# A change to a kernel

A Trainium2 kernel in raw Bass. Each change is traced through the code before it is run; then its result is given, and at the end why.

## The inputs

From the reference program:

~~~python
D_MODEL = 2048
BATCH = 1
SEQ = 256
DEPTH = 2
D_MIX = D_MODEL
HEAD_DIM = 128
N_HEADS_A = 8
N_HEADS_B = 8
D_A = N_HEADS_A * HEAD_DIM
D_B = N_HEADS_B * HEAD_DIM
IDX_HEADS = 16
IDX_DIM = 64
TOPK_MAX = 256
Q_BLOCK = 128
RET_CHUNK = 128
N_BUCKETS = 32
MAX_EXACT = 16
MAX_DISTANCE = 128
ROPE_BASE = 10000.0
EPS = 1e-6
IN_SIZES = (D_A, HEAD_DIM, HEAD_DIM, D_A, IDX_HEADS * IDX_DIM, IDX_DIM, IDX_HEADS, D_B, D_B, D_B, D_B)
N_IN = 2 * D_A + 2 * HEAD_DIM + IDX_HEADS * IDX_DIM + IDX_DIM + IDX_HEADS + 4 * D_B
DEPTH_2 = 1
PLE_DIM = 256
D_CONV = D_MODEL // 2
CONV_K = 3
D_REC = D_MODEL // 2
HG_HEAD_DIM = 128
HG_HEADS = D_REC // HG_HEAD_DIM
HG_VDIM = D_REC // HG_HEADS
CHUNK = 64
LB_FLOOR = 1e-30
IN_SPLITS = [D_CONV, D_CONV, D_CONV, D_CONV,
             D_REC, D_REC, D_REC, D_REC,
             D_MODEL, D_MODEL]
IN_COLS = sum(IN_SPLITS)
_drawn_inputs = setup_inputs
def setup_inputs(seed=0):
    out = dict(first_inputs(seed))
    for name, value in second_inputs(seed + 1).items():
        if name != "x":
            out[name + "_2"] = value
    return out
def setup_inputs(seed=0):
    import zlib
    import numpy as np
    out = dict(_drawn_inputs(seed))
    spreads = {}
    factors = {'q_norm_gain': 8.0,
     'k_norm_gain': 8.0,
     'ret_norm_gain': 4.968,
     'norm_mix_g_2': 4.236,
     'hg_norm_g_2': 64.0,
     'ple_norm_g_2': 64.0,
     'final_norm_g_2': 7.743,
     'p_2': 8.0,
     'w_ple_gate_2': 8.0,
     'w_ple_proj_2': 8.0}
    for name, (base, spread) in spreads.items():
        noise = np.random.default_rng([zlib.crc32(name.encode()), seed]).standard_normal(out[name].shape)
        drawn = base * np.exp(spread * noise) if base else spread * noise
        out[name] = __import__('jax').numpy.asarray(drawn.astype(out[name].dtype))
    for name, factor in factors.items():
        out[name] = (out[name] * factor).astype(out[name].dtype)
    return out
~~~

## The kernel

This version passes the check below. Parts that the changes do not touch are left out, as marked.

~~~python
from contextlib import ExitStack, contextmanager
import math
import numpy as np
import concourse.bass as bass
from concourse import mybir
F32 = mybir.dt.float32
F32R = mybir.dt.float32r
BF16 = mybir.dt.bfloat16
I32 = mybir.dt.int32
U8 = mybir.dt.uint8
ALU = mybir.AluOpType
ACT = mybir.ActivationFunctionType
AX = mybir.AxisListType.X
ds = bass.ds
P = 128
D = 2048
S = 256
M = S // P
KT = D // P
DEPTH = 2
HD = 128
NH = 8
# ... lines 23 to 29 left out
CH = 512
# ... lines 31 to 33 left out
GA = VA + HD
# ... lines 35 to 39 left out
VB = KB + DA
GB = VB + DA
N_IN = GB + DA
NCH = N_IN // CH
TAIL = N_IN - NCH * CH
IN2 = 6 * D
C_ID = 0
# ... lines 47 to 51 left out
C_EPS = C_NB + 1
C_HPI = C_EPS + 1
C_PW = C_HPI + 1
C_N = C_PW + 2
# ... lines 56 to 61 left out
NV2 = _at
LEVELS = 7
KPG = P // NB
# ... lines 65 to 71 stand in the diff
TURNS = [{x: x for x in range(8)}, {p + 1: p for p in range(8)}]
LAYER = NCH + 1 + 4 + 4
def constants():
# ... lines 75 to 97 left out
class Seen:
    def __init__(self, eng, sem, start=0):
        self.eng, self.sem, self.n, self.i, self.per, self.base = eng, sem, start, None, 0, 0
    def next(self, more=1):
        self.n += more
        return self.n + self.base if self.i is None else self.i * self.per + (self.base + self.n)
    def skip(self, n):
        self.n += n
    def ahead(self, n):
        v = self.next(n)
        self.n -= n
        return v
# ... lines 110 to 118 left out
def bc(ap, n):
    return ap.unsqueeze(len(ap.shape)).broadcast_to([*ap.shape, n])
def build(nc, x, c, positions, rel_bias, norm_gain, w_mod, b_mod, w_in, q_norm_gain, k_norm_gain, ret_norm_gain,
# ... lines 122 to 124 left out
    with ctx:
        def sb(name, shape, dt=F32):
            return ctx.enter_context(nc.sbuf_tensor(name, shape, dt))
        def sem(name):
            return ctx.enter_context(nc.semaphore(name))
        xres = sb("xres", [P, M, D])
        ht_hi = sb("ht_hi", [P, KT, S], F32R)
        ht_lo = sb("ht_lo", [P, KT, S], F32R)
        proj = sb("proj", [P, M, 8192])
        raw = sb("raw", [P, RAW, 4, CH])
        w_hi = sb("w_hi", [P, SPL, 2, CH], F32R)
        w_lo = sb("w_lo", [P, SPL, 2, CH], F32R)
        scr = sb("scr", [P, 6144])
        kst = sb("kst", [P, C_N])
# ... lines 139 to 144 left out
        xn = sb("xn", [P, 2, M, P])
        ktile = proj[:, 0, N_IN:N_IN + S]
        mb = proj[:, 1, N_IN:N_IN + 384]
        st = sb("st", [P, 64])
# ... lines 149 to 151 left out
        ident = kst[:, C_ID:C_ID + P]
        maskt = kst[:, C_MASK:C_MASK + 2 * P]
        eps = kst[:, C_EPS:C_EPS + 1]
        ones = kst[:, C_MASK + P:C_MASK + P + 1]
        ones128 = kst[:, C_MASK + P:C_MASK + 2 * P]
# ... lines 157 to 162 stand in the diff
        bucket = proj[:, 0, 6656:7040]
        bucket_b = proj[:, 0, 5376:5568].bitcast(BF16)
        rel = proj[:, 0, 7040:7424]
# ... lines 166 to 180 left out
        bias = scr[:, 0:3072].rearrange("p (h k) -> p h k", h=NH)
# ... lines 182 to 214 left out
        def of_layer(l):
            return lambda k: (one(acol, l * KT + k), one(modc, l * 48 + k), l == 0)
# ... lines 217 to 220 left out
        acc = ctx.enter_context(nc.psum_tensor("acc", [P, 2, M, CH], F32))
        tps = ctx.enter_context(nc.psum_tensor("tps", [P, 2, CH], F32))
        sps = ctx.enter_context(nc.psum_tensor("sps", [P, 2, CH], F32))
        key_cols = acc[:, 0, :, :]
        bias_cols = [sps[:, :, :].rearrange("p a n -> p (a n)"), acc[:, 1, :, :].rearrange("p a n -> p (a n)")]
        gates = nc.dram_tensor("gates", (DEPTH * KT, P), F32, kind="Internal").ap()
        embedded = nc.dram_tensor("embedded", (S, D), F32, kind="Internal").ap()
        p_in = proj[:, :, 2304:2560]
# ... lines 229 to 234 stand in the diff
        s_vec = sem("s_vec")
        s_pos = sem("s_pos")
        s_rb = sem("s_rb")
# ... lines 238 to 242 left out
        raw_read = sem("raw_read")
        split_used = sem("split_used")
        acc_taken = sem("acc_taken")
# ... lines 246 to 272 left out
        squares_ready = sem("squares_ready")
        row_summed = sem("row_summed")
        root_ready = sem("root_ready")
        rstd_ready = sem("rstd_ready")
        turn_in = sem("turn_in")
# ... lines 278 to 281 left out
        x_ready = sem("x_ready")
# ... lines 283 to 291 left out
        idx_causal = sem("idx_causal")
# ... lines 293 to 306 left out
        ga_ready = sem("ga_ready")
# ... lines 308 to 351 left out
        x_half = sem("x_half")
        formed_a = sem("formed_a")
        formed_d = sem("formed_d")
# ... lines 355 to 360 stand in the diff
        s_out = sem("s_out")
        x_rows = x[0].rearrange("(m p) d -> p m d", p=P)
        out_rows = out[0].rearrange("(m p) d -> p m d", p=P)
# ... lines 364 to 416 left out
        def _(sp):
# ... lines 418 to 430 left out
            def pieces(src, col, n, width=CH, kts=4):
                for j in range(RAW):
                    sp.wait_ge(raw_read, free.next(2))
                    sp.dma_start(raw[:, j, 0:kts, 0:width], src(j, col, width)).then_inc(raw_landed[j], 16)
            with loop(sp, 8, {free: 8}) as i:
                pieces(full(wm[0]), i * CH, CH)
            def land(slot, src, width=CH):
                sp.wait_ge(raw_read, free.next(2))
                sp.dma_start(raw[:, slot, :, 0:width], src).then_inc(raw_landed[slot], 16)
            for l in range(DEPTH):
                for k, g in enumerate(CHUNKS + [NCH] + [0, 1, 2, 3]):
                    rows, mods = PLAN[l][k]
                    w, width = full(wi[l] if k <= NCH else wo[l]), TAIL if g == NCH else CH
                    for j in range(4):
                        land(rows[j], w(j, g * CH, width), width)
                        if 2 * j + 1 in mods:
                            n, q, slot = mods[2 * j + 1]
                            land(slot, full(wm[n // 12])(q, n % 12 * CH, CH))
                if l == 0:
                    for j in range(RAW):
                        sp.wait_ge(raw_read, free.next(2))
                        sp.dma_start(raw[:, j, 0:2, :], wp2[:, :, j * CH:(j + 1) * CH]).then_inc(raw_landed[j], 16)
            for col, n in W2_PARTS:
                with loop(sp, n, {free: 8}) as i:
                    pieces(full(wi2), col + i * CH, CH)
            for pair in CONV_PAIRS:
                for col in pair:
                    pieces(full(wi2), col, CH)
            with loop(sp, 4, {free: 8}) as i:
                pieces(two, i * CH, CH)
            with loop(sp, 4, {free: 8}) as i:
                pieces(full(wo2), i * CH, CH)
# ... lines 463 to 469 stand in the diff
        def _(pe):
            pe.sem_inc(split_used, SPL)
# ... lines 472 to 476 left out
            lo = Seen(pe, raw_read, 8)
            taken = Seen(pe, acc_taken)
            t_in, t_lo = Seen(pe, turn_in), Seen(pe, turn_lo)
# ... lines 480 to 490 stand in the diff
                    layer_pair(x + 2)
                if x < 8:
# ... lines 493 to 503 stand in the diff
                        if turned_x and first and x < 8:
                            t_lo.skip(2)
                            pe.wait_ge(turn_lo, t_lo.ahead(2))
                        if x % group == 0:
                            pe.wait_ge(acc_taken, taken.next())
                        pe.wait_ge(raw_read, lo.next(reads))
                        for u, kt in enumerate(kts):
                            for m in range(M):
                                hi_m, lo_m = (a[:, kt, m * P:(m + 1) * P] for a in (ht_hi, ht_lo))
                                start, stop = x % group == 0 and u == 0, x % group == group - 1 and u == len(kts) - 1
# ... lines 514 to 516 left out
                                mm = pe.matmul(o, lo_m, w_hi[:, slot, u, 0:width], start=False, stop=stop)
                        mm.then_inc(split_used, 1)
# ... lines 519 to 541 left out
            def chunk_halves(n):
                return [(h % SPL, (2 * h, 2 * h + 1)) for h in range(8)] * n
            early = [0]
            def early_pair(p, source, wait):
# ... lines 546 to 548 left out
                for e in range(2):
                    pe.wait_ge(turn_lo, t_lo.ahead(0))
                    for m in range(M):
                        o = e * S + m * P
                        tr = pe.transpose(tps[:, p % 2, o:o + P], source(2 * p + e, m), ident)
# ... lines 554 to 715 left out
            def retention(l, u):
# ... lines 717 to 729 left out
                for b in range(2):
                    h = 2 * p + b
                    if u < 16 and n == 0:
                        pe.wait_ge(rot_done, rd.next())
                        for w, col in enumerate((QB, KB)):
                            for m in range(M):
                                tr = pe.transpose(tps[:, b, w * S + m * P:w * S + (m + 1) * P],
# ... lines 737 to 753 left out
            def output_columns(k, m):
                col = GA + k * HD if k < NH else VB + (k - NH) * HD
# ... lines 756 to 762 left out
            def embedding_turned(t, x, first):
                if x == 11:
                    pe.wait_ge(p_landed, 16)
                    for k in range(2):
                        for m in range(M):
                            o = k * S + m * P
                            tr = pe.transpose(tps[:, 0, o:o + P], p_in[:, m, k * P:(k + 1) * P], ident)
                    tr.then_inc(p_turned, 1)
# ... lines 771 to 778 stand in the diff
                gemm(1, chunk_halves(2), 8, at=(l, 2), side=index_start)
                gemm(1, chunk_halves(2), 8, at=(l, 4), side=index)
                gemm(1, chunk_halves(2), 8, at=(l, 6), side=lambda t, x, first: gate_and_keys(l, x))
                gemm(1, chunk_halves(2), 8, at=(l, 8), side=heads)
                gemm(1, chunk_halves(2), 8, at=(l, 10), side=lambda t, x, first: heads(1 + l, x, False))
                gemm(1, chunk_halves(2), 8, at=(l, 12), side=lambda t, x, first: retention(l, x))
                gemm(1, chunk_halves(1), 8, at=(l, 14), width=TAIL, side=last_retention(l))
                if l == 0:
                    gemm(1, chunk_halves(2), 8, at=(l, 15), ready=early_ready,
# ... lines 788 to 793 left out
            def x_added(p):
                if p in (0, 4, 6):
                    pe.wait_ge(x_ready, 2 + 4 * (DEPTH - 1) + (2 if p == 0 else p // 2 + 1))
# ... lines 797 to 826 left out
            def hgrn(t, x, first):
                g, n, c = 2 * t + x // 8, x % 8, x // 8
                begin = first and x < 8
                if n == 1:
                    pe.wait_ge(hg_in, hin.next())
                    for b in range(2):
                        for m in range(M):
                            tr = pe.transpose(tps[:, 0, b * S + m * P:b * S + (m + 1) * P], xn[:, b, m, :], ident)
# ... lines 835 to 846 left out
            def conv_turn(b, u=True, gate=True):
                pe.wait_ge(cv_in, cin.next())
                pe.wait_ge(cv_y, cy.next())
                for m in range(M):
                    if u:
                        tr = pe.transpose(tps[:, b, m * P:(m + 1) * P], xn[:, b, m, :], ident)
                    if gate:
                        tr = pe.transpose(tps[:, b, S + m * P:S + (m + 1) * P], lgc[:, b, m, :], ident)
# ... lines 855 to 858 left out
            def conv_second(t, x, first):
                if x in (2, 3, 5, 6):
                    conv_turn((2, 3, 5, 6).index(x) % 2, gate=False)
                if 10 <= x < 14:
                    if x == 10:
                        pe.wait_ge(hg_y, 1 + NH)
                    for b in range(2):
                        col = 3072 + (2 * (x - 10) + b) * P
                        pe.wait_ge(cv_y, cy.ahead(1 + b))
                        pe.wait_ge(turn_lo, t_lo.next())
                        for m in range(M):
                            tr = pe.transpose(tps[:, b, m * P:(m + 1) * P], proj[:, m, col:col + P], ident)
                        tr.then_inc(turned, 1)
# ... lines 872 to 876 left out
            def last_gates(t, x, first):
                if first and (x == 1 or x == 3):
                    pe.wait_ge(turn_lo, t_lo.ahead(2))
                    for b in range(2):
                        conv_turn(b, u=False)
# ... lines 882 to 891 left out
            def mixed(p):
                pe.wait_ge(turn_in, t_in.next(2))
            def mixed_columns(k, m):
                return xn[:, k % 2, m, :]
            def x_mixed(p):
                if p in (0, 4, 6):
                    pe.wait_ge(acc_taken, mixed_from + (2 if p == 0 else p // 2 + 1))
            gemm(3, chunk_halves(1), 4, ready=outputs_ready, side=last_gates)
            gemm(1, chunk_halves(1), 4, side=early_side(0, mixed_columns, mixed))
            mixed_from = taken.n + 2
# ... lines 902 to 908 stand in the diff
            act.sem_inc(ret_taken, 2)
            act.dma_start(prow_i, positions.partition_broadcast(P)).then_inc(s_pos, 16)
            for m in range(M):
# ... lines 912 to 916 left out
            act.dma_start(xres[:, :, :], x_rows).then_inc(s_x, 16)
            landed = [Seen(act, s, 16 * 8) for s in raw_landed]
            slot_free = Seen(act, split_used)
            results = Seen(act, split_used, SPL)
            groups = [0]
# ... lines 922 to 926 left out
            def split(turns, nh, group, width=CH, halves=2, evac=None, side=None, side_per=None, at=None,
                      prior=None, flush=True, turning=None, scales=None):
                gb = nh // group
                base = groups[0] % 2
                groups[0] += turns * gb
                def take(g, b):
                    act.wait_ge(split_used, results.next(group))
                    evac(g, b)
                def body(t, first):
                    for x in range(nh):
# ... lines 937 to 959 left out
                        if first and prior and x == 3:
                            last, n = prior
# ... lines 962 to 983 left out
            def layer_pair(p, scales):
                if p % 2:
                    act.wait_ge(formed_d, p // 2 + 1)
                    t_out.skip(2)
                else:
                    act.wait_ge(turned, t_out.next(2))
                    if p >= 2:
                        act.wait_ge(turn_lo, 2 + 2 * KT + 2 * (p - 1))
                    for e in range(2):
                        scale, bias, _ = scales(2 * p + e)
                        r = act.activation(h32[:, p % 2, e, :], tps[:, p % 2, e * S:(e + 1) * S], ACT.Identity,
                                           scale=scale, bias=bias)
                    r.then_inc(formed_a, 1)
                    act.wait_ge(formed_a, p // 2 + 1)
                act.activation(ht_hi[:, 2 * p:2 * p + 2, :], h32[:, p % 2, :, :], ACT.Copy).then_inc(turn_hi, 2)
# ... lines 999 to 1013 left out
            def row_square(m, g, at):
                act.activation(proj[:, m, at + g * CH:at + (g + 1) * CH], xres[:, m, g * CH:(g + 1) * CH], ACT.Square,
                               accum_out=st[:, 56 + 4 * m + g:57 + 4 * m + g]).then_inc(squares_ready, 1)
            def row_squares(g, at):
                for m in range(M):
                    row_square(m, g, at)
# ... lines 1020 to 1034 left out
            def scaled_rows():
                act.wait_ge(rstd_ready, 1)
                for m in range(M):
                    for e in range(2):
                        act.activation(xs[:, m, e * 1024:(e + 1) * 1024], xres[:, m, e * 1024:(e + 1) * 1024], ACT.Copy,
                                       scale=st[:, 22 + m:23 + m]).then_inc(xs_ready, 1)
            for n in range(24):
# ... lines 1042 to 1052 left out
                act.activation(o, key_cols[:, n % 2, :], ACT.Abs, bias=kst[:, C_NB:C_NB + 1]).then_inc(spread_read, 1)
                act.wait_ge(spread_read, n + 1)
                act.activation(o, o, ACT.Relu, bias=ones, scale=-1.0).then_inc(onehot_ready, 1)
                if n == 16 or n == 17:
                    act.wait_ge(onehot_used, 16)
                    act.activation(bias[:, :, (n - 16) * P:(n - 15) * P],
                                   bias_cols[n - 16].rearrange("p (k h) -> p h k", h=NH), ACT.Copy).then_inc(bias_ready, 1)
            act.wait_ge(onehot_used, 24)
            act.activation(bias[:, :, 2 * P:3 * P], bias_cols[0].rearrange("p (k h) -> p h k", h=NH),
                           ACT.Copy).then_inc(bias_ready, 1)
            act.wait_ge(xt_ready, KT // 2)
# ... lines 1064 to 1066 left out
            from_embedding = [0, 0]
            def embedding_tiles(t, x, first):
                if x == 15:
# ... lines 1070 to 1075 stand in the diff
                    act.activation(emb[:, :, g * CH:(g + 1) * CH], acc[:, (from_embedding[1] + g) % 2, :, :], ACT.Copy)\
                       .then_inc(acc_taken, 1)
            gtu, grd, gout = Seen(act, gate_turned), Seen(act, gate_rows), Seen(act, gate_out)
            def scaled_by_row(o, b, func):
                for m in range(M):
                    r = act.activation(o[:, m, :], acc[:, b, m, :], func, scale=st[:, 22 + m:23 + m])
                r.then_inc(acc_taken, 1)
            def row_steps(x, wait, count):
# ... lines 1084 to 1087 left out
                if x == 10:
                    row_root()
                    act.wait_ge(rstd_ready, count)
            def to_proj(width=CH, func=ACT.Copy, base=0, step=CH, rows=False):
                def evac(g, b):
                    if rows:
                        return scaled_by_row(proj[:, :, ds(base + g * step, width)], b, func)
                    act.activation(proj[:, :, ds(base + g * step, width)], acc[:, b, :, 0:width], func)\
                       .then_inc(acc_taken, 1)
                return evac
            for l in range(DEPTH):
                first_acc = 2 + LAYER * l
                def index_keys(t, x, first):
                    if l and x == 4:
                        act.wait_ge(acc_taken, first_acc)
# ... lines 1103 to 1291 left out
            for col, n in W2_PARTS:
# ... lines 1293 to 1296 left out
                if col == GATES:
                    split(n // 2, 16, 8, evac=evac, side=hgrn, side_per={s: 2 for s in (hgt, hgf, hgd1, hgd2, hga, hgo)},
                          prior=prior, flush=False)
                else:
                    split(n // 2, 16, 8, evac=evac, side=first_columns if col == REC else None, prior=prior, flush=False)
                prior = evac, n - 1
# ... lines 1303 to 1318 left out
            def outputs(t, x, first):
# ... lines 1320 to 1322 left out
                if first and x in (2, 3, 6, 7):
                    for k in range(2) if x == 2 else range(2, 4) if x == 3 else range(2 * x - 8, 2 * x - 6):
                        act.wait_ge(cv_y, 2 + (NH if k < 4 else NH - 4 + k + 1))
                        act.activation(ht_hi[:, NH + k, :], yp[:, k, :], ACT.Copy).then_inc(ya_hi, 1)
            def conv_evac(pair):
                def evac(g, b):
                    col = pair[g]
# ... lines 1330 to 1332 left out
            for pair, side in zip(CONV_PAIRS, (hgrn_end, None, conv_first, conv_second)):
                evac = conv_evac(pair)
                split(1, 16, 8, evac=evac, side=side, prior=prior, flush=False)
                prior = evac, 1
                ngroups += 2
            split(3, 8, 4, side=outputs, prior=prior)
            split(1, 8, 4, side=lambda t, x, first: early_tiles(x, 0, False))
            def last_inputs(t, x, first):
                early_tiles(x, None, True)
                if x == 10:
                    act.dma_start(emb_in, embedded.rearrange("(m p) d -> p m d", p=P)).then_inc(emb_landed, 16)
# ... lines 1344 to 1379 stand in the diff
            dve.sem_inc(mod_taken, 1)
            dve.sem_inc(turn_lo, 2)
            dve.sem_inc(dots_used, 2)
# ... lines 1383 to 1391 left out
            results = Seen(dve, split_used, SPL)
            groups = [0]
            t_hi, t_lo = Seen(dve, turn_hi), Seen(dve, turn_lo)
            def split(turns, nh, group, width=CH, halves=2, evac=None, side=None, side_per=None, at=None,
                      turning=None, scales=None, prior=None, prior_at=3, flush=True):
                gb = nh // group
                base = groups[0] % 2
                groups[0] += turns * gb
                def take(g, b):
                    dve.wait_ge(split_used, results.next(group))
                    evac(g, b)
                def body(t, first):
                    for x in range(nh):
# ... lines 1405 to 1426 left out
                        if at and x % 8 in mods:
                            n, q, slot = mods[x % 8]
# ... lines 1429 to 1432 left out
                        if first and prior and x == prior_at:
                            last, n, size = prior
# ... lines 1435 to 1467 left out
            def layer_pair(p, scales):
                if p % 2:
                    dve.wait_ge(turned, 2 + KT + 2 * p + 2)
                    if p >= 2:
                        dve.wait_ge(turn_lo, 2 + 2 * KT + 2 * (p - 1))
                    for e in range(2):
                        scale, bias, _ = scales(2 * p + e)
                        r = dve.tensor_scalar(h32[:, p % 2, e, :], tps[:, p % 2, e * S:(e + 1) * S], scale, bias,
                                              ALU.mult, ALU.add)
                    r.then_inc(formed_d, 1)
                dve.wait_ge(turn_hi, t_hi.next(2))
                t_lo.skip(2)
                dve.tensor_tensor(ht_lo[:, 2 * p:2 * p + 2, :], h32[:, p % 2, :, :], ht_hi[:, 2 * p:2 * p + 2, :].bitcast(F32),
                                  ALU.subtract).then_inc(turn_lo, 2)
# ... lines 1482 to 1545 left out
            root, accs = Seen(dve, root_ready), Seen(dve, acc_taken, 2)
            sqr = Seen(dve, squares_ready)
# ... lines 1548 to 1595 left out
            row_inverse()
            with loop(dve, 3, {m_free: 2, m_sum: 2, own: 16, **{s: 32 for s in m_land}}) as i:
                mod_turn(i + 1)
# ... lines 1599 to 1605 stand in the diff
                dve.wait_ge(mod_taken, mtk.next(12 if l else 8))
                dve.scalar_tensor_tensor(acol[:, l * KT:(l + 1) * KT], modc[:, l * 48 + KT:l * 48 + 2 * KT], 1.0,
                                         v1("norm_gain", l * KT, KT), ALU.add, ALU.mult).then_inc(scale_ready, 1)
                dve.wait_ge(scale_ready, l + 1)
            def gains_of_second(t, x, first):
# ... lines 1611 to 1621 stand in the diff
                        dve.wait_ge(dots_used, du.next())
                        for m in range(M):
                            o = slice(0, P) if m == 0 else slice(P, 384)
                            w = WI + 2 * k + e
                            r = dve.scalar_tensor_tensor(idx[:, o], sps[:, e, o], proj[:, m, w:w + 1], idx[:, o],
                                                         ALU.mult, ALU.add)
                        r.then_inc(dots_used, 1)
                def index(t, x, first):
                    if x == 4:
                        dve.wait_ge(acc_taken, accs.next(3))
# ... lines 1632 to 1643 left out
                def scales(a, z):
                    dve.wait_ge(root_ready, root.next())
                    dve.reciprocal(st[:, 4:22].rearrange("p (m h) -> p m h", m=M)[:, :, a:z],
                                   st[:, 24:42].rearrange("p (m h) -> p m h", m=M)[:, :, a:z]).then_inc(rstd_ready, 1)
# ... lines 1648 to 1697 left out
                def retention(u):
# ... lines 1699 to 1720 left out
                    if u % 4 == 2 and 10 <= u <= 22:
                        dve.wait_ge(ret_root, rrt.next())
                        link(dve.reciprocal(st[:, 4:8], st[:, 0:4]))
                        for n in range(4):
                            col = VB + (2 * (u // 4 - 2) + n // 2) * HD
# ... lines 1726 to 1732 stand in the diff
                    lower_bound()
                split(1, 16, 8, at=(l, 2))
                link(dve.memset(idx, 0.0))
                split(1, 16, 8, at=(l, 4), side=index)
                split(1, 16, 8, at=(l, 6), side=norms_and_selection)
                dve.wait_ge(ga_ready, gar.next())
# ... lines 1739 to 1743 left out
                def rotate(h):
                    if h == 0:
                        dve.wait_ge(acc_taken, 2 + LAYER * l + 11)
# ... lines 1747 to 1753 left out
                    dve.tensor_tensor(x2, t4[2], t4[3], ALU.add).then_inc(rot_done, 1)
# ... lines 1755 to 1760 left out
                    retention(16 + x)
                    early_tiles(x, 0, False, of_outputs(l))
                split(1, 8, 8, at=(l, 14), width=TAIL, side=last_retention)
# ... lines 1764 to 1776 stand in the diff
                    gated(g, b)
                    at = slice(g * CH, (g + 1) * CH)
                    dve.wait_ge(acc_taken, 2 + LAYER - 4)
                    for m, done in enumerate((x_half, x_ready)):
                        y = proj[:, 1, 1024 + m * CH:1024 + (m + 1) * CH]
                        dve.tensor_tensor(xres[:, m, at], xres[:, m, at], y, ALU.add).then_inc(done, 1)
                def embedding_tiles(t, x, first):
                    if x == 15:
                        dve.wait_ge(p_hi, 1)
# ... lines 1786 to 1801 stand in the diff
            hsg, hln, hwr, har, hrt = (Seen(dve, s) for s in (hg_sig, hg_ln, hg_w, hg_a, hg_rstd))
            bsc = hb.rearrange("p (m t) -> p m t", m=M)
            lfs = hs[:, 0:S].rearrange("p (m t) -> p m t", m=M)
# ... lines 1805 to 1936 left out
            def add_x(g, b):
                xs = xres[:, :, ds(g * CH, CH)]
                dve.tensor_tensor(xs, acc[:, b, :, :], xs, ALU.add).then_inc(acc_taken, 1)
# ... lines 1940 to 1944 left out
            def weighted(g):
                dve.wait_ge(acc_taken, accs.next())
                e, xs = (a[:, :, g * CH:(g + 1) * CH] for a in (emb_in, xres))
                link(dve.tensor_tensor(e, e, proj[:, :, g * CH:(g + 1) * CH], ALU.mult))
                dve.tensor_tensor(xs, xs, e, ALU.add).then_inc(x_ready, 1)
# ... lines 1950 to 1954 left out
            def last_rows(t, x, first):
# ... lines 1956 to 1958 left out
            split(1, 16, 8, prior=(add_x, 3, 8), side=gate_columns)
            split(1, 16, 8, side=last_rows)
            at = slice(3 * CH, 4 * CH)
            dve.wait_ge(fin_g, 16)
            for m in range(M):
# ... lines 1964 to 1975 stand in the diff
        def _(pool):
            pool.sem_inc(x_ready, 2)
            pool.wait_ge(s_const, 16)
            pool.tensor_copy(key_pick.rearrange("p (k b) -> p k b", b=NB), bc(ident, NB)).then_inc(pick_ready, 1)
# ... lines 1980 to 1983 left out
            xfree = Seen(pool, turned)
            rstd, accs = Seen(pool, rstd_ready), Seen(pool, acc_taken, 2)
            qnf, lbf = (Seen(pool, s) for s in (qn_turned, logits_ready))
            idr, slr, yr, ybr = Seen(pool, idx_ready), Seen(pool, sel_ready), Seen(pool, y_ready, 2), Seen(pool, yb_ready)
            mbr = Seen(pool, mb_ready)
            ktn = Seen(pool, k_turned)
            def turn(n, make):
                with loop(pool, n, {xfree: 2}) as i:
# ... lines 1992 to 1999 stand in the diff
                for m in range(M):
                    o = t[:, 0:P] if m == 0 else t[:, P:384]
                    pool.affine_select(out=o, in_=o, compare_op=ALU.is_ge, fill=fill, base=m * P,
# ... lines 2003 to 2011 stand in the diff
                    r = pool.tensor_copy(xn[:, 0, :, 64 * e:64 * e + 64], proj[:, :, KI:KI + ID])
                r.then_inc(k_ready, 1)
                pool.wait_ge(idx_ready, idr.next())
                causal(idx, -3e38, idx_causal)
                pool.wait_ge(acc_taken, accs.next(3))
                pool.wait_ge(rstd_ready, rstd.next())
                rs9 = st[:, 4:22].rearrange("p (m h) -> p m h", m=M)
                pool.tensor_tensor(xn[:, 1, :, :], proj[:, :, KA:KA + HD], bc(rs9[:, :, 8], HD), ALU.mult)\
# ... lines 2020 to 2022 left out
                pool.wait_ge(acc_taken, accs.next())
                pool.wait_ge(rstd_ready, rstd.next())
                pool.wait_ge(mb_ready, mbr.next(2))
# ... lines 2026 to 2029 left out
                with loop(pool, 2, {qnf: 4, lbf: 4}) as i:
                    for n in range(4):
                        h, b = i * -4 + (4 + n), n % 2
                        pool.wait_ge(qn_turned, qnf.next())
                        pool.tensor_tensor(xn[:, b, :, :], proj[:, :, ds(i * (-4 * HD) + (QA + (4 + n) * HD), HD)],
                                           rs9[:, :, ds(h, 1)].broadcast_to([P, M, HD]), ALU.mult).then_inc(qn_ready, 1)
                        pool.wait_ge(logits_ready, lbf.next())
                        pool.tensor_tensor(lb_s[:, b, :], bias[:, ds(h, 1), :].rearrange("p a k -> p (a k)"), mb,
                                           ALU.add).then_inc(lb_ready, 1)
                accs.skip(4)
                for p in range(NH // 2):
                    if p == 0 or p == 2:
                        pool.wait_ge(acc_taken, accs.next(1 if p else 3))
                    pool.wait_ge(yb_ready, ybr.next(2))
# ... lines 2044 to 2057 stand in the diff
            accs.skip(12)
            def hgrn_scale():
                pool.wait_ge(hg_ss, hss.next(2))
                link(pool.tensor_tensor(st[:, 2:4], st[:, 0:2], eps.broadcast_to([P, M]), ALU.add))
                pool.tensor_tensor(st[:, 4:6], st[:, 2:4], kst[:, C_PW:C_PW + 2], ALU.pow).then_inc(hg_rstd, 1)
            def hgrn_inputs(g):
                pool.wait_ge(hg_turned, hin.next())
                pool.tensor_copy(xn[:, 0, :, :], proj[:, :, g * HD:(g + 1) * HD])
                pool.tensor_copy(xn[:, 1, :, :], proj[:, :, 1024 + g * HD:1024 + (g + 1) * HD]).then_inc(hg_in, 1)
# ... lines 2067 to 2093 left out
            pool.wait_ge(acc_taken, accs.next(4))
            for k in range(4):
                conv_inputs(k)
            pool.wait_ge(acc_taken, accs.next(2))
            for k in range(4, 8):
                conv_inputs(k, gate=False)
            pool.wait_ge(acc_taken, accs.next(2))
# ... lines 2101 to 2106 left out
            pool.wait_ge(acc_taken, accs.next(4))
            turn(KT // 4, mix(0))
            pool.wait_ge(acc_taken, accs.next(2))
            turn(KT // 8, mix(8 * P))
            pool.wait_ge(acc_taken, accs.next(2))
            turn(KT // 8, mix(12 * P))
            pool.wait_ge(fin_g, 16)
            for g in range(3):
                pool.wait_ge(x_ready, 2 + 8 + g + 1)
                at = slice(g * CH, (g + 1) * CH)
# ... lines 2117 to 2122 stand in the diff
def kernel(**inputs):
    import concourse.bacc as bacc
    from concourse.bass_utils import run_bass_kernel_spmd
# ... lines 2126 to 2135 left out
~~~

## The check

Each version is built for the chip and then run in the instruction-level simulator with its race detector on. The run must end, and the outputs must be finite and agree with the reference within bounds. A version can fail by a data race, a semaphore race, a deadlock, NaN or inf, wrong values, a read of memory that it has not written, or a refusal by the build. The simulator fills memory that was never written with NaN and refuses most reads of bytes that still belong to an earlier tile.

## Change 1, to the kernel above

~~~diff
--- before.py
+++ after.py
@@ -65,7 +65,7 @@
 CHUNKS = [6, 5, 4, 3, 2, 1, 0, 7, 8, 9, 10, 11, 12, 13]
 FULL = (1, 3, 5, 7)
 PIECES = [{1: FULL, 2: FULL, 3: FULL, 4: FULL, 5: FULL, 6: (1, 3), 8: (1, 3, 7), 9: (1, 3, 7), 10: FULL, 11: FULL,
-           15: (1, 3), 16: (1, 3, 7), 17: (1, 3, 7), 18: FULL},
+           13: (3, 7), 15: (1, 3), 16: (1, 3, 7), 17: (1, 3, 7), 18: (1, 3)},
           {1: (3, 7), 2: (1, 3, 7), 3: (1, 3, 7), 4: (1, 5), 5: (1, 5), 6: (1, 3), 8: (1, 3)}]
 RAW = 4
 SPL = 4
@@ -157,6 +157,7 @@
         macc = scr[:, 3072:5120].rearrange("p (b e n) -> p b e n", b=2, e=2)
         macc_h = proj[:, :, 6144:7168].rearrange("p e (b n) -> p b e n", b=2)
         xs = proj[:, :, 0:D]
+        xl = proj[:, :, D:2 * D]
         onehot = proj[:, 0, 5632:6656].rearrange("p (b n) -> p b n", b=2)
         rb_diag = proj[:, 0, 5600:5600 + KPG * NH]
         key_pick = proj[:, 1, 4096:4096 + P * NB // 2].bitcast(BF16)
@@ -229,6 +230,7 @@
         pt_hi, pt_lo = ht_hi[:, 4:6, :], ht_lo[:, 4:6, :]
         emb = proj[:, :, 4096:6144]
         xg = proj[:, :, 2048:2048 + 3 * CH]
+        end_sums = st[:, 44:54].rearrange("p (m g) -> p m g", m=M)
         emb_in = proj[:, 1, 4096:8192].rearrange("p (m n) -> p m n", m=M)
         s_const = sem("s_const")
         s_x = sem("s_x")
@@ -355,6 +357,10 @@
         gate_ready = sem("gate_ready")
         rows_done = [sem(f"rows_done{m}") for m in range(M)]
         x_scaled = sem("x_scaled")
+        rows_scaled = [sem(f"rows_scaled{m}") for m in range(M)]
+        first_rows = sem("first_rows")
+        end_squares = sem("end_squares")
+        end_summed = sem("end_summed")
         emb_out = sem("emb_out")
         emb_landed = sem("emb_landed")
         fin_g = sem("fin_g")
@@ -463,7 +469,7 @@
             with loop(sp, 4, {free: 8}) as i:
                 pieces(full(wg2), i * CH, CH)
             for m in range(M):
-                sp.wait_ge(rows_done[m], 2)
+                sp.wait_ge(rows_done[m], 3)
                 sp.dma_start(out_rows[:, m, :], proj[:, m, 0:D]).then_inc(s_out, 16)
             sp.wait_ge(s_out, 16 * M)
         @block.tensor
@@ -480,11 +486,12 @@
             def layer_pair(p):
                 if p >= 2:
                     pe.wait_ge((formed_a, formed_d)[p % 2], p // 2)
+                for m in range(M):
+                    pe.wait_ge(rows_scaled[m], p // 2 + 1)
                 for e in range(2):
-                    pe.wait_ge(turn_in, t_in.next())
                     for m in range(M):
-                        o = e * S + m * P
-                        tr = pe.transpose(tps[:, p % 2, o:o + P], xn[:, e, m, :], ident)
+                        o, col = e * S + m * P, (2 * p + e) * P
+                        tr = pe.transpose(tps[:, p % 2, o:o + P], xl[:, m, col:col + P], ident)
                     tr.then_inc(turned, 1)
             def layer_ready(x):
                 if x < 6:
@@ -493,11 +500,32 @@
                     t_lo.skip(2)
                     pe.wait_ge(turn_lo, t_lo.ahead(2))
             def gemm(turns, halves, group, width=CH, side=None, side_per=None, at=None,
-                     turned_x=False, ready=None, reads=1):
+                     turned_x=False, ready=None, reads=1, by_rows=False):
                 assert turns == 1 or not at
                 base = taken.n % 2
+                def last_by_rows(n):
+                    buf = (n // group + base) % 2
+                    for m in range(M):
+                        for x, (slot, kts) in enumerate(halves[n:]):
+                            if m == 0:
+                                pe.wait_ge(raw_read, lo.next(reads))
+                            for u, kt in enumerate(kts):
+                                hi_m, lo_m = (a[:, kt, m * P:(m + 1) * P] for a in (ht_hi, ht_lo))
+                                o = acc[:, buf, m, 0:width]
+                                pe.matmul(o, hi_m, w_hi[:, slot, u, 0:width], start=False, stop=False)
+                                pe.matmul(o, hi_m, w_lo[:, slot, u, 0:width], start=False, stop=False)
+                                mm = pe.matmul(o, lo_m, w_hi[:, slot, u, 0:width], start=False,
+                                               stop=x == 3 and u == len(kts) - 1)
+                            if m == 1:
+                                mm.then_inc(split_used, 1)
+                        if m == 0:
+                            mm.then_inc(first_rows, 1)
                 def body(t, first):
                     for x, (slot, kts) in enumerate(halves):
+                        if by_rows and x >= len(halves) - 4:
+                            if x == len(halves) - 4:
+                                last_by_rows(x)
+                            continue
                         buf = (x // group + base) % 2
                         if ready and first:
                             ready(x)
@@ -771,8 +799,8 @@
             def next_layer(t, x, first):
                 if x == 2:
                     pe.wait_ge(mod_taken, m_taken.ahead(1))
-                if x >= 2:
-                    layer_pair(x - 2)
+                    layer_pair(0)
+                    layer_pair(1)
             for l in range(DEPTH):
                 pe.wait_ge(mod_taken, m_taken.ahead(1))
                 gemm(1, chunk_halves(2), 8, at=(l, 0), turned_x=l == 0, ready=layer_ready if l else None)
@@ -902,7 +930,7 @@
             gemm(1, chunk_halves(2), 8, ready=early_ready, side=late_side(mixed_columns, mixed))
             gemm(1, chunk_halves(2), 8, side=early_side(8, x_columns, x_mixed))
             gemm(1, chunk_halves(2), 8, ready=early_ready, side=late_side(x_columns, x_mixed))
-            gemm(1, chunk_halves(2), 8)
+            gemm(1, chunk_halves(2), 8, by_rows=True)
         @block.scalar
         def _(act):
             act.sem_inc(acc_taken, 2)
@@ -1070,6 +1098,12 @@
                     act.wait_ge(p_turned, 1)
                     act.activation(pt_hi, tps[:, 0, :].rearrange("p (k t) -> p k t", t=S), ACT.Copy).then_inc(p_hi, 1)
             def embedding_out(t, x, first):
+                if first and x in (0, 1):
+                    for c in (2 * x, 2 * x + 1):
+                        if c == 0:
+                            act.wait_ge(rstd_ready, 4)
+                        act.activation(xl[:, 0, c * CH:(c + 1) * CH], xres[:, 0, c * CH:(c + 1) * CH], ACT.Copy,
+                                       scale=st[:, 22:23]).then_inc(rows_scaled[0], 1)
                 if first and x in (-1, 0, 1, 4):
                     g = (-1, 0, 1, 4).index(x)
                     act.wait_ge(split_used, from_embedding[0] + g + 1)
@@ -1344,36 +1378,40 @@
                     act.dma_start(proj[:, 0, 4096:6144], final_norm_g_2.partition_broadcast(P)).then_inc(fin_g, 16)
             split(1, 16, 8, side=last_inputs)
             split(1, 16, 8, side=lambda t, x, first: early_tiles(x, 8, False, gains("ple_norm_g_2")))
+            def end_square(m, g):
+                act.activation(proj[:, m, g * CH:(g + 1) * CH], xres[:, m, g * CH:(g + 1) * CH], ACT.Square, scale=D ** -0.5,
+                               accum_out=end_sums[:, m, g:g + 1]).then_inc(end_squares, 1)
             def gate_tiles(t, x, first):
                 early_tiles(x, None, True, gains("ple_norm_g_2"))
                 row_steps(x, lambda g: act.wait_ge(acc_taken, ngroups + 8 + g + 1), 3 * DEPTH + 2)
                 if x == 15:
                     act.wait_ge(x_ready, 2 + 8 + 1)
-                    row_squares(0, 0)
+                    for m in range(M):
+                        act.activation(end_sums[:, m, 4:5], eps, ACT.Copy).then_inc(end_squares, 1)
+                        end_square(m, 0)
             def last_rows(t, x, first):
                 if x == 7 or x == 15:
                     act.wait_ge(x_ready, 2 + 8 + x // 8 + 2)
-                    row_squares(x // 8 + 1, 0)
-            def last_gates(g, b):
-                if g == 0:
-                    gate_last(g, b)
-                else:
                     for m in range(M):
-                        act.activation(proj[:, m, 3 * CH:4 * CH], acc[:, b, m, :], ACT.Sigmoid, scale=st[:, 22 + m:23 + m])\
-                           .then_inc(gate_ready, 1)
+                        end_square(m, x // 8 + 1)
             gate_first, gate_last = (to_proj(func=ACT.Sigmoid, base=a, rows=True) for a in (0, 2 * CH))
             split(1, 16, 8, evac=gate_first, side=gate_tiles, flush=False)
-            split(1, 16, 8, evac=last_gates, side=last_rows, prior=(gate_first, 1))
-            act.activation(st[:, 40:41], eps, ACT.Sqrt)
+            split(1, 16, 8, evac=gate_last, side=last_rows, prior=(gate_first, 1), flush=False)
+            last = (groups[0] - 1) % 2
+            at = slice(3 * CH, 4 * CH)
             for m in range(M):
+                if m == 0:
+                    act.wait_ge(first_rows, 1)
+                else:
+                    act.wait_ge(split_used, results.next(8))
+                act.activation(proj[:, m, at], acc[:, last, m, :], ACT.Sigmoid, scale=st[:, 22 + m:23 + m])\
+                   .then_inc(gate_ready, 1)
                 act.wait_ge(x_half, 2 + m)
-                row_square(m, 3, 0)
-                act.wait_ge(row_summed, rsum.next())
-                act.activation(st[:, 2 + m:3 + m], st[:, m:m + 1], ACT.Sqrt, bias=eps, scale=1.0 / D).then_inc(root_ready, 1)
-            for m in range(M):
-                act.wait_ge(x_scaled, 3)
+                end_square(m, 3)
+                act.wait_ge(x_scaled, 2)
                 act.wait_ge(rstd_ready, 3 * DEPTH + 3 + m)
-                act.activation(proj[:, m, 0:3 * CH], xg[:, m, :], ACT.Copy, scale=st[:, 22 + m:23 + m]).then_inc(rows_done[m], 1)
+                act.activation(proj[:, m, 0:2 * CH], xg[:, m, 0:2 * CH], ACT.Copy, scale=st[:, 22 + m:23 + m])\
+                   .then_inc(rows_done[m], 1)
         @block.vector
         def _(dve):
             dve.sem_inc(raw_read, 8)
@@ -1599,7 +1637,7 @@
             mod_take(7)
             rl, sc, lbr, prb, ho = (Seen(dve, s) for s in (relu_ready, scores_ready, lb_ready, probs_ready, heads_out))
             du, rsr, rtk, rrt = Seen(dve, dots_used, 1), Seen(dve, rs_ready), Seen(dve, ret_taken, 2), Seen(dve, ret_root)
-            gar, xfree, mbr = Seen(dve, ga_ready), Seen(dve, x_ready), Seen(dve, idx_causal)
+            gar, mbr = Seen(dve, ga_ready), Seen(dve, idx_causal)
             mbd = Seen(dve, mb_ready)
             mtk = Seen(dve, mod_taken, 1)
             def gains_of_layer(l):
@@ -1611,11 +1649,21 @@
                 if x == 1:
                     mod_take(19)
                     gains_of_layer(1)
+            def rows_by_scale(c):
+                if c == 0:
+                    dve.wait_ge(rstd_ready, 4)
+                dve.tensor_scalar(xl[:, 1, c * CH:(c + 1) * CH], xres[:, 1, c * CH:(c + 1) * CH], st[:, 23:24], None,
+                                  ALU.mult).then_inc(rows_scaled[1], 1)
+            def layer_rows(t, x, first):
+                if first and x < 2:
+                    rows_by_scale(2 + x)
             gains_of_layer(0)
             for l in range(DEPTH):
                 if l:
                     split(1, 4, 1, halves=1, side=gains_of_second, prior=(last_rows, 3, 8), prior_at=2)
                     row_scale()
+                    rows_by_scale(0)
+                    rows_by_scale(1)
                 def index_sum(k):
                     for e in range(2):
                         dve.wait_ge(relu_ready, rl.next())
@@ -1726,7 +1774,7 @@
                             r = dve.tensor_scalar(proj[:, n % 2, col:col + HD], ro[:, n // 2, n % 2, :], mv[:, n, 0:1],
                                                   st[:, 4 + n:5 + n], ALU.subtract, ALU.mult)
                         r.then_inc(yb_ready, 2)
-                split(1, 16, 8, at=(l, 0), turning=TURNS[l], scales=of_layer(l))
+                split(1, 16, 8, at=(l, 0), turning=TURNS[l], scales=of_layer(l), side=layer_rows if l else None)
                 if l == 0:
                     dve.wait_ge(s_const, 16)
                     angles()
@@ -1764,13 +1812,17 @@
                 accs.skip(8)
                 def gated(g, b, l=l):
                     dve.wait_ge(gate_bc, 16 * (l + 1))
-                    dve.wait_ge(x_ready, xfree.next())
                     e = g % 2
                     dve.tensor_tensor(proj[:, 1, e * 1024:(e + 1) * 1024].rearrange("p (m n) -> p m n", m=M),
                                       acc[:, b, :, :],
                                       proj[:, 0, ds(g * CH, CH)].unsqueeze(1).broadcast_to([P, M, CH]),
                                       ALU.mult).then_inc(acc_taken, 1)
-                owners[gated] = {xfree: 2}
+                def gated_rows(g, b, l=l):
+                    gated(g, b)
+                    t = xres[:, :, g * CH:(g + 1) * CH]
+                    dve.wait_ge(acc_taken, 2 + LAYER * (l + 1) - 4 - 3 + g)
+                    dve.tensor_tensor(t, t, proj[:, 1, g % 2 * 1024:(g % 2 + 1) * 1024].rearrange("p (m n) -> p m n", m=M),
+                                      ALU.add).then_inc(x_ready, 1)
                 def outputs_turned(t, x, first):
                     early_tiles(x, None, True, of_outputs(l))
                 def last_rows(g, b):
@@ -1786,16 +1838,16 @@
                         dve.tensor_tensor(pt_lo, tps[:, 0, :].rearrange("p (k t) -> p k t", t=S), pt_hi.bitcast(F32),
                                           ALU.subtract).then_inc(p_lo, 1)
                 if l == 0:
-                    split(1, 16, 8, evac=gated, at=(l, 15), side=outputs_turned, flush=False)
-                    split(1, 16, 8, evac=lambda g, b: gated(g + 2, b), at=(l, 17), prior=(gated, 1, 8),
+                    split(1, 16, 8, evac=gated_rows, at=(l, 15), side=outputs_turned, flush=False)
+                    split(1, 16, 8, evac=lambda g, b: gated_rows(g + 2, b), at=(l, 17), prior=(gated_rows, 1, 8),
                           side=embedding_tiles, flush=False)
                     accs.skip(4)
                 else:
-                    split(1, 16, 8, evac=gated, side=outputs_turned, flush=False)
-                    split(1, 16, 8, evac=lambda g, b: gated(g + 2, b), prior=(gated, 1, 8), flush=False,
+                    split(1, 16, 8, evac=gated_rows, side=outputs_turned, flush=False)
+                    split(1, 16, 8, evac=lambda g, b: gated_rows(g + 2, b), prior=(gated_rows, 1, 8), flush=False,
                           side=lambda t, x, first: early_tiles(x, 8, False, gains("norm_mix_g_2")))
                 accs.skip(4)
-            prior = (gated, 3, 8)
+            prior = (gated_rows, 3, 8)
             def first_columns(t, x, first):
                 early_tiles(x, None, True, gains("norm_mix_g_2"))
                 row_steps(x)
@@ -1964,12 +2016,12 @@
                 dve.wait_ge(gate_ready, m + 1)
                 link(dve.tensor_tensor(emb_in[:, m, at], emb_in[:, m, at], proj[:, m, at], ALU.mult))
                 dve.tensor_tensor(xres[:, m, at], xres[:, m, at], emb_in[:, m, at], ALU.add).then_inc(x_half, 1)
-            for m in range(M):
-                dve.wait_ge(squares_ready, sqr.next(7 if m == 0 else 1))
-                dve.tensor_reduce(st[:, m:m + 1], st[:, 56 + 4 * m:60 + 4 * m], AX, ALU.add).then_inc(row_summed, 1)
-                dve.wait_ge(root_ready, root.next())
-                dve.reciprocal(st[:, 22 + m:23 + m], st[:, 2 + m:3 + m]).then_inc(rstd_ready, 1)
+                dve.wait_ge(end_squares, 9 + m)
+                dve.tensor_reduce(st[:, m:m + 1], end_sums[:, m, :], AX, ALU.add).then_inc(end_summed, 1)
+                dve.wait_ge(x_scaled, 3)
                 dve.wait_ge(rstd_ready, 3 * DEPTH + 3 + m)
+                dve.tensor_scalar(proj[:, m, 2 * CH:3 * CH], xg[:, m, 2 * CH:3 * CH], st[:, 22 + m:23 + m], None, ALU.mult)\
+                   .then_inc(rows_done[m], 1)
                 dve.scalar_tensor_tensor(proj[:, m, at], xres[:, m, at], st[:, 22 + m:23 + m], proj[:, 0, 4096 + 3 * CH:6144],
                                          ALU.mult, ALU.mult).then_inc(rows_done[m], 1)
         @block.gpsimd
@@ -1992,8 +2044,6 @@
                     for b in range(2):
                         pool.wait_ge(turned, xfree.next())
                         make(xn[:, b, :, :], 2 * i + b).then_inc(turn_in, 1)
-            def x_tile(o, k):
-                return pool.tensor_tensor(o, xres[:, :, ds(k * P, P)], bc(st[:, 22:24], P), ALU.mult)
             def proj_tile(col):
                 return lambda o, k: pool.tensor_copy(o, proj[:, :, ds(col + k * P, P)])
             def causal(t, fill, done):
@@ -2003,9 +2053,9 @@
                                        pattern=[[-1, (m + 1) * P]], channel_multiplier=1).then_inc(done, 1)
             xs = Seen(pool, acc_taken, 2)
             for l in range(DEPTH):
-                pool.wait_ge(rstd_ready, rstd.next())
+                rstd.skip(1)
                 if l:
-                    turn(KT // 2, x_tile)
+                    xfree.skip(KT)
                 pool.wait_ge(acc_taken, accs.next(3))
                 pool.wait_ge(turned, xfree.ahead(2))
                 for e in range(2):
@@ -2044,14 +2094,9 @@
                     y, gb = (proj[:, :, a + p * S:a + (p + 1) * S] for a in (VB, GB))
                     pool.tensor_tensor(y, y, gb, ALU.mult).then_inc(yg_ready, 1)
                 xfree.skip(KT)
-                for g in range(4 if l else 3):
-                    pool.wait_ge(acc_taken, accs.next())
-                    b = g % 2
-                    t = xres[:, :, g * CH:(g + 1) * CH]
-                    pool.tensor_tensor(t, t, proj[:, 1, b * 1024:(b + 1) * 1024].rearrange("p (m n) -> p m n", m=M),
-                                       ALU.add).then_inc(x_ready, 1)
+                accs.skip(4)
                 if l == 0:
-                    accs.skip(1 + 4)
+                    accs.skip(4)
             xfree.skip(KT)
             hin, hbr, hwr, hss = (Seen(pool, s) for s in (hg_turned, hg_b, hg_w, hg_ss))
             pool.wait_ge(acc_taken, accs.next(4))
@@ -2117,6 +2162,9 @@
                 pool.tensor_tensor(xg[:, :, at], xres[:, :, at],
                                    proj[:, 0, 4096 + g * CH:4096 + (g + 1) * CH].unsqueeze(1).broadcast_to([P, M, CH]),
                                    ALU.mult).then_inc(x_scaled, 1)
+            for m in range(M):
+                pool.wait_ge(end_summed, m + 1)
+                pool.tensor_tensor(st[:, 22 + m:23 + m], st[:, m:m + 1], kst[:, C_PW:C_PW + 1], ALU.pow).then_inc(rstd_ready, 1)
 _INS = ["x", "c", "positions", "rel_bias", "norm_gain", "w_mod", "b_mod", "w_in", "q_norm_gain", "k_norm_gain",
         "ret_norm_gain", "w_out", "p_2", "norm_mix_g_2", "w_in_2", "conv_w_2", "lb_param_2", "hg_norm_g_2",
         "w_a_out_2", "w_b_out_2", "w_o_2", "ple_norm_g_2", "w_ple_gate_2", "w_ple_proj_2", "final_norm_g_2"]
~~~

### Trace

1. Hunks in order.
- `PIECES`: two layer-0 weight pieces move from chunk 18 to chunk 13.
- `xl` = proj columns 2048:4096; `end_sums` = st 44:54; new semaphores; SP waits 3 on `rows_done`.
- PE: `layer_pair` transposes `xl`; `last_by_rows` splits the last four halves of the last gemm by row block; `next_layer` runs pairs 0 and 1 at x == 2.
- ACT: half of `xl` in `embedding_out`; new final sums and final rows.
- DVE: other half of `xl`; residual adds (`gated_rows`); new tail.
- Pool: `x_tile` turns, the `rstd_ready` wait and residual adds removed; final pow added.

2. PIECES. The old layer-0 count was 20+2+3+3+4+4+2+3+3+4 = 48; the new one is 36+2+2+3+3+2 = 48, twelve chunks of four. `mod_take(19)` therefore still names the last chunk. PLAN and the consuming code are left out. Whether the accumulator in `macc` meets another use during chunk 13 is not decided by printed lines.

3. Who fills `xl` before PE reads it? Pair p reads columns 256p to 256p+255, inside 512-column chunk c = p//2, and PE waits `rows_scaled[m] >= p // 2 + 1`. Pairs 0 and 1 need c=0, pair 2 needs 2 increments, pair 7 needs 4. ACT writes m=0: c=0,1 at x=0 and c=2,3 at x=1. DVE writes m=1: c=0,1 after `row_scale()`, then c=2,3 at x=0,1. Both begin at `rstd_ready` 4, which is 3 counts of layer 0 plus one. Every read is covered.

4. What else lies in 2048:4096? `p_in` at 2304:2560 is read by PE before `p_turned`, which ACT waits before `p_hi`; DVE waits `p_hi`. `emb` starts at 4096 and the gate rows and gated buffers end at 2048. Layer 1's chunks 6 and 5 are evacuated into 3072:3584 and 2560:3072. A completed chunk needs all sixteen k tiles, so all transposes out of `xl` precede it.

5. Can the new waits form a cycle around the embedding groups? PE at x=2 needs group 0 taken (`embedding_out` at -1), then `rows_scaled` 1 from ACT x=0 and from DVE after `row_scale`. PE x=3 needs group 1 taken, also at ACT x=0, after rows that depend only on rstd. Pair 2 at layer x=0 needs `formed_a` 1, made at ACT turn x=1, and `rows_scaled` 2. Pair 4 needs 3, made at x=1. ACT's fifth split needs PE layer x=0, which needs group 2 taken, at ACT x=1. No later event is needed by an earlier one. The root for rstd 4 sits in left-out ACT lines; layer pair 0 already depended on it through Pool.

6. tps reuse. Pairs 0 and 1 have no `formed` wait. Their last readers were ACT and DVE embedding or output tiles and DVE's `mod_take(19)`, issued before each engine's `rows_scaled` increment; the Trainium skill gives ACT and DVE strict FIFO queues. Later pairs wait `formed_a` or `formed_d`.

7. Turn counters. Pool's `turn(KT // 2, ...)` advanced `xfree` and `turn_in` by 16. PE no longer calls `t_in.next()` there, Pool skips KT, and `turned` still receives 16. `ahead(2)` keeps its value. `rstd.skip(1)` keeps the later rstd values.

8. Residual adds. `LAYER` = 14+1+4+4 = 23. `gated_rows` waits 18+g at l=0: 2 initial, 15 chunks, then g+1, correct. At l=1 it waits 41+g: 2+23+15+1 = 41, correct. Layer-0 g=3 goes to `last_rows`, waiting 21, the same formula. Could another increment satisfy 44 early? The next ACT evacuation needs eight halves, and DVE produces the lo parts of the last four after its prior at x=3; so no. `x_ready` gets 3+1 then 4, as before. Pool's skips are 4+4 against 3+5 at l=0, and 4 against 4.

9. Does the dropped `x_ready` wait in `gated` uncover the product buffer? It guarded Pool's read. The reader is now DVE itself, two groups earlier in the same FIFO, with waits between.

10. `last_by_rows`. n=12, so buf is that of group 1. x=8..11 ran normally with start at x=8. The m=0 pass waits `raw_read` four times; halves 12 to 15 lie in four distinct slots, filled once 8..11 have raised `split_used`. Nothing needs a release during the m=0 pass. The m=1 pass gives four increments, so the total holds. Does ACT's read of m=0 collide with PE writing m=1? acc[b, m] is 512 fp32, 2 KiB, one bank each. The skill's collision rule is per bank and quadrant, so the two do not meet. `first_rows` sits on the last m=0 matmul, and the skill states that matmuls complete in order.

11. Final sums. `end_squares`: x=15 gives 4, `last_rows` 2+2 makes 8, the m loop 9 and 10; DVE waits 9+m. Columns 0..4 of each row are written: eps in 4, squares scaled by D**-0.5 in 0..3. The sum is mean square plus eps, and Pool raises it to `C_PW`, the exponent already used for `hgrn_scale`. All operands are SBUF and `hgrn_scale` already runs this pow on Pool, so Pool is legal.

12. Tail order. ACT: sigmoid m, `gate_ready`, wait `x_half` 2+m (layer 0 left 1), square, wait rstd 9+m. DVE: residual, reduce, wait `x_scaled` 3, wait rstd. Pool: three xg groups, then `end_summed` m+1, pow into st 22+m. ACT's sigmoid read of st 22+m precedes its square, which precedes Pool's write. For m=1 the same chain holds with st 23. ACT's 0:1024 needs `x_scaled` 2; DVE's 1024:1536 waits 3. DVE's overwrite of square junk is covered by `end_squares`. `rows_done` gets 1+2 = 3, matching SP.

13. The skipped flush leaves group 1 to the explicit loop; `(groups[0] - 1) % 2` is its buffer, and `results.next(8)` is consumed once at m=1. Group 0 still increments `acc_taken` through `gate_last`.

14. Weighing: no printed count or ordering fails. The riskiest new access is the ACT read of acc[:, last, 0, :] beside running matmuls, closed by `act.wait_ge(first_rows, 1)` and separate banks. The remaining doubt is the piece moved to chunk 13 and the unseen part of st 44:54. The forecast is a pass.

Verdict before the run: it passes the check (chance of passing: 77 in 100).

### Result

The version passed the check. It also gave the right result on a Trainium2 chip.

## Why change 1 passed

A near version deadlocked:

~~~text
DeadlockException: Deadlock detected!
simulate(): machine quiescent with 19 timeline(s) still parked — deadlock:
  core 0 I-11419: parked on SemWait { wait: SyncWait { sync_type: semaphore, id: 148, ant_name: Some("turned"), wait_mode: sem_ge_imm, wait_value: Some(64), wait_reg: None }, receive_overhead_ns: 8 }
  core 0 I-14884: parked on SemWait { wait: SyncWait { sync_type: semaphore, id: 149, ant_name: Some("turn_hi"), wait_mode: sem_ge_imm, wait_value: Some(78), wait_reg: None }, receive_overhead_ns: 7 }
[cut]
~~~

From that version to this one:

~~~diff
--- before.py
+++ after.py
@@ -1848,5 +1848,5 @@
                           side=lambda t, x, first: early_tiles(x, 8, False, gains("norm_mix_g_2")))
                 accs.skip(4)
-            prior = (gated, 3, 8)
+            prior = (gated_rows, 3, 8)
             def first_columns(t, x, first):
                 early_tiles(x, None, True, gains("norm_mix_g_2"))
~~~

The layer-1 residual sum needs four `x_ready` increments, and its last group is not run inside the loop. It is left by `flush=False` and handed on as `prior = (gated_rows, 3, 8)`. `gated_rows` waits for `acc_taken`, adds the product into `xres` and raises `x_ready`. The two start counts, four from layer 0 (three `gated_rows` and `last_rows`) and four from layer 1 make 10, the value that `x_added(6)` asks for: 2 + 4 + 4.

With `(gated, 3, 8)` the group is multiplied and counted in `acc_taken`, but nothing adds it to `xres`, since this change also took the adds away from Pool. `x_ready` stops at 9, and PE cannot turn pair 6.

The message fits that pair. Going by the printed wait `2 + KT + 2 * p + 2`, which counts one block of 16 before layer 1, `turned` for pair 6 of the next block is 2 + 48 + 14 = 64. `turn_hi`, with layer 0's x tiles as well, is 64 + 14 = 78. Those are the two printed waits, likely ACT waiting on PE's transposes and DVE waiting on ACT, which raises `turn_hi`. The cut message does not show PE's own wait. The rule comes from the code's counts.

The trace in hindsight. The forecast was right. Step 8 decided it: "`x_ready` gets 3+1 then 4" is the count that the near version broke, though the step neither quoted the deferred `prior` tuple nor compared the total with PE's wait for 10. Steps 2, 5 and 13 rested in part on left-out lines: PLAN, the root behind `rstd_ready` 4, and the flush code. The pass settles the doubts over chunk 13 and st 44:54 for the simulator, and the correct result on the chip adds to that for the run made.

To carry over. When a sum and its semaphore increment move from one engine into another's evacuation function, follow every place that runs that function, the deferred last group passed as `prior` included, and add up the increments against the largest wait.
